# A change to a kernel

A Trainium2 kernel in raw Bass. Each change is traced through the code before it is run; then its result is given, and at the end why.

## The inputs

From the reference program:

~~~python
D_MODEL = 1024
BATCH = 1
SEQ = 256
DEPTH = 1
HEAD_DIM = 64
N_HEADS_A = D_MODEL // (2 * HEAD_DIM)
N_HEADS_B = D_MODEL // (2 * HEAD_DIM)
WIDTH_A = N_HEADS_A * HEAD_DIM
WIDTH_B = N_HEADS_B * HEAD_DIM
MIX_WIDTH = WIDTH_A + WIDTH_B
N_IDX_HEADS = 8
IDX_DIM = 64
TOPK_MAX = 256
D_FF = 2816
N_BUCKETS = 32
MAX_DISTANCE = 128
SPARSE_BLOCK = 32
SB_BLOCK = 128
N_SUBLAYERS = 3
N_MOD = 3 * N_SUBLAYERS
EPS = 1e-6
IN_SIZES = [WIDTH_A, WIDTH_A, WIDTH_A, N_IDX_HEADS * IDX_DIM, IDX_DIM, N_IDX_HEADS,
            WIDTH_B, WIDTH_B, WIDTH_B]
IN_COLS = sum(IN_SIZES)
IN_SPLITS = list(np.cumsum(IN_SIZES)[:-1])
DEPTH_2 = 2
N_A = DEPTH_2 // 2
N_B = DEPTH_2 - N_A
DIFF_HEADS = 8
DIFF_HEAD_DIM = 64
DIFF_V_DIM = 2 * DIFF_HEAD_DIM
DIFF_QK_WIDTH = DIFF_HEADS * 2 * DIFF_HEAD_DIM
DIFF_V_WIDTH = DIFF_HEADS * DIFF_V_DIM
MLA_HEADS = 8
MLA_NOPE = 128
MLA_ROPE = 64
MLA_V = 128
Q_LORA = 384
KV_LORA = 256
D_FF_2 = 4 * D_MODEL
ROPE_THETA = 10000.0
SUBLN_EPS = 1e-5
def setup_inputs(seed=0):
    out = dict(first_inputs(seed))
    for name, value in second_inputs(seed + 1).items():
        if name != "x":
            out[name + "_2"] = value
    return out
def setup_inputs(seed=0):
    import zlib
    import numpy as np
    out = dict(_drawn_inputs(seed))
    spreads = {}
    factors = {'g_out_b': 3.159,
     'attn_norm_g_2': 3.169,
     'lambda_q2_2': 8.0,
     'lambda_k2_2': 6.884,
     'subln_g_2': 4.569,
     'kv_in_norm_g_2': 8.0,
     'kv_norm_g_2': 8.0,
     'q_norm_g_2': 8.0,
     'mlp_norm_g_2': 2.743,
     'final_norm_g_2': 7.879,
     'lambda_q1_2': 6.194,
     'lambda_k1_2': 3.055}
    for name, (base, spread) in spreads.items():
        noise = np.random.default_rng([zlib.crc32(name.encode()), seed]).standard_normal(out[name].shape)
        drawn = base * np.exp(spread * noise) if base else spread * noise
        out[name] = __import__('jax').numpy.asarray(drawn.astype(out[name].dtype))
    for name, factor in factors.items():
        out[name] = (out[name] * factor).astype(out[name].dtype)
    return out
~~~

## The kernel

This version passes the check below. Parts that the changes do not touch are left out, as marked.

~~~python
from collections import Counter, namedtuple
from contextlib import ExitStack
import numpy as np
import concourse.bass as bass
from concourse import mybir
P = 128
D = 1024
T = 256
UW = 1024
CW = 2 * UW
NR = 5
NS = 5
# ... lines 13 to 15 left out
DFF = 2816
# ... lines 17 to 26 left out
COLS = {}
# ... lines 28 to 41 left out
LAST = 3
# ... lines 43 to 52 left out
    def spread(units, mods, wide=1.15):
        out, rest = [], [("ada", m) for m in mods for _ in range(8)]
# ... lines 55 to 62 left out
        units = []
# ... lines 64 to 69 left out
    rest = ffn("ffn0_", DFF // P, ("gate", "up"), 8)
# ... lines 71 to 89 left out
        self.at, self.free = at, []
# ... lines 91 to 95 left out
    def give(self, place, *free):
        place.free = list(free)
        if place in self.leaving:
            self.leaving.remove(place)
        else:
            self.items.append(place)
# ... lines 102 to 111 left out
    def add(self, part, when=lambda: True):
        self.waiting.append((part, when))
# ... lines 114 to 139 left out
        at, part = self.active.pop(0)
# ... lines 141 to 144 left out
        self.name, self.t, self.half = name, {}, {}
SHAPES = {}
def schedule():
# ... lines 148 to 151 left out
    def add(kind, **fields):
        key = (kind, *fields)
        if key not in SHAPES:
            SHAPES[key] = namedtuple("Step", ("kind", *fields))
        steps.append(SHAPES[key](kind, *fields.values()))
    def tick(name, n=1):
        counts[name] += n
        return name, counts[name]
    def stat(n=1):
        stats[0] += n
        assert stats[0] <= 400
        return stats[0] - n
# ... lines 164 to 168 left out
    banks = Places([Place(b) for b in range(4, 8)])
    fix = [Place(b) for b in range(4)]
# ... lines 171 to 191 left out
        free = [t for u in (2 * (n - NR), 2 * (n - NR) + 1) for t in raw_free.get(u, [])]
        add("load", chunk=n, free=latest(*free))
    def feed(until=None, limit=100):
        while not hold and limit and pos["unit"] < (until or len(stream)):
            limit -= 1
            n, w = pos["unit"], pos["split"]
            kind, m = stream[n]
            if kind == "ada":
                k = ada_count[m]
                ada_count[m] += 1
                ada_done[m, k] = tick("ada")
                raw_free[n] = [ada_done[m, k]]
                add("ada", chunk=n // 2, side=n % 2, m=m, k=k)
            elif kind == "pad":
                raw_free[n] = []
            else:
                if w >= NS and w - NS not in released:
                    return
                tick("hi")
                raw_free[n] = [tick("lo")]
                add("split", chunk=n // 2, side=n % 2, w=w, gains=gains_of(kind, m))
                pos["split"] += 1
            pos["unit"] += 1
            if n % 2:
                load_chunk()
    def one_unit():
        hold.clear()
        feed(limit=1)
        hold.append(0)
    def unit(name):
        feed()
        w = pos["used"]
        assert weights[w] == name and w < pos["split"], (weights[w], name)
        pos["used"] += 1
        return w
    def release(w):
        released.add(w)
        t = tick("used")
        assert t[1] == w + 1
        return t
    def block(b, at, w, parts, between=None):
# ... lines 233 to 240 left out
    def wide_block(b, w, parts, ks=range(8)):
        add("wide", b=b.at, free=b.free if ks[0] == 0 else [], w=w, ks=list(ks), ready=[parts.t[k] for k in ks],
            start=ks[0] == 0, stop=ks[-1] == 7, done="used" if ks[-1] == 7 else None)
    def last_units(names, meeting, cross, between=None, late=False):
        units, meets, done = [], [], [[None, None], [None, None]]
        order = [(n, 0, f) for n in range(LAST) for f in range(2)] + [(n, 1, f) for f in range(2) for n in range(LAST)]
        if not cross.halves:
            order = [(0, 0, 0), (0, 0, 1), (1, 0, 0), (1, 0, 1), (0, 1, 0), (2, 0, 0), (2, 0, 1), (1, 1, 0), (2, 1, 0),
                     (0, 1, 1), (1, 1, 1), (2, 1, 1)]
        if late:
            order = [(n, i, f) for n in range(LAST) for i in range(2) for f in range(2)]
        for n, i, f in order:
            if n == len(units):
                if n and between is not None:
                    between()
# ... lines 256 to 261 stand in the diff
            ends = "used" if (i, f) == (1, 1) else "acc" if n == LAST - 1 else None
            add("row", i=i, f=f, w=units[n], act=act, ready=ready, free=[], start=False, stop=n == LAST - 1, done=ends)
            if ends == "used":
                t = release(units[n])
            elif ends:
                t = tick("acc")
            if n == LAST - 1:
                done[i][f] = t
                if not cross.halves:
                    cross.part(i, f, t)
# ... lines 272 to 278 stand in the diff
            return (parts.name, k), parts.t[k]
        done, start = [[None, None], [None, None]], 0
        def unit_half(n, w, i, act, ready):
            last = n == len(names) - 1
            for f in range(2):
                ends = "used" if (i, f) == (1, 1) else "acc" if last else None
                add("row", i=i, f=f, w=w, act=act, ready=ready, free=fix[2 * i].free + fix[2 * i + 1].free if n == 0 else [],
                    start=n == 0, stop=last, done=ends)
                if ends == "used":
                    t = release(w)
                elif ends:
                    t = tick("acc")
# ... lines 291 to 311 stand in the diff
            meets = pair(chunks[n + m])
            if late and m == LAST - 1:
                hold.clear()
                feed(limit=2)
                hold.append(n)
            return meets
        for n in range(start, len(names)):
            if late and n == LAST or n == quiet:
                hold.append(n)
            if cross is not None and n == len(names) - LAST:
                hold.append(n)
                return last_units(names[n:], last_pair, cross, between, late)
            act, ready = pair(chunks[n])
            w = unit(names[n])
            for i in range(2):
# ... lines 327 to 332 stand in the diff
        return done
    def root(sums, after):
        v, r = stat(), stat()
        add("root", sums=sums, v=v, r=r, after=after, xv=tick("xv"))
        return r, tick("xr")
    def rstd(ssq, width, n, eps, after, eps_t=None):
# ... lines 339 to 341 left out
    def normed(src, dst, n, eps, after, eps_t=None):
# ... lines 343 to 352 left out
    def turn(at, chunks, after):
        held = [banks.take() for _ in range(chunks)]
        tok = {}
        for i in range(2):
            for c in range(chunks):
                add("turn", b=held[c].at, free=held[c].free, i=i, at=at + c * P, after=after[i])
                tok[c] = tick("turn")
        return [(held[c], tok[c]) for c in range(chunks)]
    def chunk_parts(parts, k, b, tk, s=None, s_t=None, give=True, at=0, mate=()):
        hi, lo = tick("phi"), tick("plo")
# ... lines 363 to 365 left out
        parts.t[k] = [lo]
# ... lines 367 to 375 left out
    def ada_columns(m, at, after=()):
        add("mod_add", m=m, at=at, ada=ada_done[m, 7], after=list(after))
        return tick("mod")
    def scale_columns(m, at, g, after=()):
# ... lines 380 to 390 left out
    def gate_back(k, slot, after=()):
        add("gate_back", k=k, slot=slot, sent=gate_sent[0], after=list(after))
        return f"gate{slot}", 16 * (1 + k // 2)
    class Crossing:
        halves = True
        def __init__(self, outs, slot=None, gate=None, table=None, factor=None):
# ... lines 397 to 403 stand in the diff
        def square_bank(self, i, f, after):
            add("x_square_bank", i=i, f=f, sums=self.q[i], after=after)
            return tick("xsq")
        def gated_bank(self, i, f, after):
            add("x_gated", i=i, f=f, slot=self.slot, after=after, gate=self.gate())
            self.gated[i, f] = tick("xg")
            return self.gated[i, f]
        def mean(self, i):
            self.r[i] = root(self.q[i], self.summed)
        def update(self, i, f):
            if f == 0:
                self.p[i] = stat(2)
            if self.slot is None:
                if self.factor is None:
                    add("x_add", i=i, f=f, after=self.done[i][f])
                else:
                    r, t_r = self.factor.r[i]
                    add("x_scaled_add", i=i, f=f, r=r, r_t=t_r, after=self.done[i][f])
                t = tick("xnew")
                fix[2 * i + f].free = [t]
            else:
                r, t_r = self.r[i]
                add("x_gated_add", i=i, f=f, r=r, r_t=t_r, after=self.gated[i, f])
                t = tick("xnew")
# ... lines 428 to 433 stand in the diff
            for i in range(2):
                for f in range(2):
                    t = self.square(i, f, 4 + 2 * i + f, self.p[i], self.new[i, f])
# ... lines 437 to 441 left out
                    self.r[i] = r, tick("xr")
                else:
                    add("inverse", sums=self.p[i], v=v, r=r, after=t, xv=tv)
# ... lines 445 to 478 stand in the diff
            parts.half[k, i] = hi, lo
            if i:
                parts.t[k] = latest(parts.half[k, 0][1], lo)
        def split(self, i, *pairs):
            for g in pairs:
                for n, (parts, scale, shift, after) in enumerate(self.outs):
                    hi, lo = tick("xhi"), tick("xlo")
                    add("x_split", parts=parts.name, i=i, g=g, after=self.z[n, i, g], hi=hi)
                    for k in (2 * g, 2 * g + 1):
                        parts.half[k, i] = hi, lo
                        if i:
                            parts.t[k] = latest(parts.half[k, 0][1], lo)
        def first(self, done):
# ... lines 492 to 494 left out
            self.summed = t = self.square_bank(0, 1, done[1])
            self.mean(0)
            fix[1].free = [self.gated_bank(0, 1, t)]
            if self.table is not None:
# ... lines 499 to 558 stand in the diff
        def part(self, i, f, tok):
            self.done.setdefault(i, {})[f] = tok
            self.update(i, f)
        def second(self, done):
            pass
        def finish_pairs(self, limit):
            held, tok = [banks.take() for _ in range(4)], {}
# ... lines 566 to 576 left out
        def finish(self, limit=100):
            four = [banks.take() for _ in range(4)]
            held = four + fix
# ... lines 580 to 611 left out
    def busy(n):
        b = banks.take()
        add("busy", b=b.at, free=b.free, n=n)
        banks.give(b, tick("busy"))
# ... lines 616 to 619 left out
        free = hid["free"].pop(s)
        sg, hm = tick("sg"), tick("hm")
# ... lines 622 to 628 left out
        hi, lo = tick("hhi"), tick("hlo")
# ... lines 630 to 636 left out
    def hidden_wide(j, gate, up, t_gate, t_up):
        s, m = j % hid["ring"], hid["work"] % 2
        hid["work"] += 1
        free = hid["free"].pop(s)
# ... lines 641 to 644 left out
        else:
            add("hidden_gated", gate=gate.at, up=up.at, t_gate=t_gate, t_up=t_up, m=m, copied=tick("lows", 2), free=hid[m],
                summed=tick("sums", 2), sg=tick("sg"))
            banks.give(gate, ("sums", counts["sums"] - 1))
            banks.give(up, ("sums", counts["sums"]))
        hm = tick("hm")
        hi, lo = tick("hhi"), tick("hlo")
# ... lines 652 to 654 left out
    def first_two(names, parts, lag):
        held, units = [banks.take(), banks.take()], [unit(n) for n in names]
        for step in range(8 + lag):
            for n, (b, w) in enumerate(zip(held, units)):
                k = step - lag * n
# ... lines 660 to 667 stand in the diff
            fix[2 * i].free = fix[2 * i + 1].free = [t]
            ts.append(t)
        def turned():
            now = {}
            for n in range(2):
                b = banks.take()
                tk = tick("rturn")
                free = hid["free"].pop(2 * n) + hid["free"].pop(2 * n + 1)
                hi, lo = tick("hhi"), tick("hlo")
                add("rows_turned", n=n, b=b.at, bank=b.free, rows=ts, full=tk, free=latest(*free), hi=hi)
                banks.give(b, lo)
                for c in range(2):
                    now[2 * n + c] = 2 * n + c, [lo]
            return now
        return turned
    def feed_forward(name, blocks, gated, parts, cross, extra=None, made=(), ahead=None, turned=None):
        now = dict(enumerate(made))
        hid["ring"] = 8 if gated else 5
        order = ffn_steps(blocks, len(made), 1 if gated else 2) if turned is None else ffn_steps(blocks, 4, 1, 2)
        for what, j in order[:-LAST]:
# ... lines 688 to 705 left out
            elif j not in now:
# ... lines 707 to 711 left out
                else:
                    held, ts = [], []
# ... lines 714 to 735 left out
    n1 = Chunks("n1")
    banks.items = [banks.items[n] for n in (3, 0, 1, 2)]
# ... lines 738 to 747 left out
    held = fix + [banks.take() for _ in range(4)]
    for b, names in zip(held[4:], ([], [("silu", 1)], [("silu", 2)], [])):
        b.free = names
# ... lines 751 to 753 left out
    for k in range(8):
# ... lines 755 to 760 left out
        lane = "pool" if 1 < k < 7 else "dve"
        hi, lo = tick("nhi"), tick("nlo" if lane == "dve" else "nlo_p")
        add("first_chunk", k=k, src=zs[k][0:2] if k == 0 else None, full=zs[k][3], cols=t_cols, z=tick("z0"), hi=hi, lane=lane)
        n1.t[k] = [hi, lo]
# ... lines 765 to 772 left out
        units = [unit(("ffn0_fg", k)), unit(("ffn0_fu", k))]
        order = by_column[k]
# ... lines 775 to 813 left out
    def modulations(now=False):
# ... lines 815 to 830 left out
        tk = tick("tab")
# ... lines 832 to 850 left out
    cross = Crossing([(n1, ("mod", 16), ("mod", 24), lambda: latest(got["sh1"], got["sc1"]))], 0, lambda: got["g0"], "ln")
# ... lines 852 to 854 left out
    t_q, born, rest = {}, {}, [2]
# ... lines 856 to 860 left out
        tk = tick("pt")
# ... lines 862 to 870 left out
        tk = tick("pv")
# ... lines 872 to 875 left out
    def index_part():
        t_s = [[], []]
        for hh in range(8):
# ... lines 879 to 882 left out
            t, ts = tick("relu"), [tick("score"), tick("score")]
# ... lines 884 to 906 left out
        b, tk = banks.take(), tick("spl")
# ... lines 908 to 918 left out
        b, tk = times_v(pt, "va", 64, 64 * hh, [t, t_va])
# ... lines 920 to 923 left out
    def stick_head(hh):
        blk = hh // 2
        b, tk = banks.take(), tick("stl")
# ... lines 927 to 931 left out
        b2, tk = banks.take(), tick("stc")
# ... lines 933 to 938 left out
        yield 3
        b, tk = times_v(lg, "vb", 64, 64 * hh, [t, t_vb])
        add("stick_out", hh=hh, b=b.at, full=tk)
# ... lines 942 to 948 stand in the diff
    for i in range(2):
        add("values", i=i, a=2 * i, b=2 * i + 1, a_t=done[i][0], b_t=done[i][1])
        t_va, t_vb = tick("va"), tick("vb")
        fix[2 * i].free, fix[2 * i + 1].free = [t_va], [t_vb]
# ... lines 953 to 961 left out
        tk = tick("ixt")
# ... lines 963 to 969 left out
        feed(limit=1)
# ... lines 971 to 985 left out
    def half_out(a, chunk, after, junk):
        ts = half_norms(a, after[-1], junk)
# ... lines 988 to 997 left out
    for hh in range(8):
        side.add(stick_head(hh), lambda hh=hh: ripe(12 + hh // 2, 16 + hh // 2))
    side.add(half_out(512, 4, t_b, 4096), lambda: len(t_b) == 8 and len(t_sel) == 2)
    side.add(half_out(0, 0, t_a, 5120), lambda: len(t_a) == 8 and 7 in o1.t)
    for hh in range(8):
        side.add(sparse_head(hh), lambda hh=hh: ripe(hh // 2, 4 + hh // 2) and sel_at and side.now >= sel_at[0] + 3)
# ... lines 1004 to 1008 left out
        tk = block(b, 0, unit(("in_t", j)), n1, side.nudge if n else rows_of_index)
# ... lines 1010 to 1024 left out
        side.step(False)
    units_done = [0]
    def during_out():
        units_done[0] += 1
# ... lines 1029 to 1035 stand in the diff
    add("lambda_load", after=("ixl", counts["ixl"]))
    cross = Crossing([(n1, ("cl", COLS["attn_g"]), None, list)], 0, lambda: got["g2"], "ln")
    feed_forward("ffn1_", DFF // P, True, n1, cross, modulations, (), other_gates, turned)
# ... lines 1039 to 1046 left out
        tk = tick("tabs")
# ... lines 1048 to 1055 left out
        at, t_tables = by
# ... lines 1057 to 1067 left out
    def during_v():
        turns.append(0)
        if len(turns) == 2:
            cross.norms()
# ... lines 1072 to 1078 stand in the diff
    tick("lexp")
    for i in range(2):
        r, t_r = cross.r[i]
        add("diff_values", i=i, r=r, r_t=t_r, full=done[i])
# ... lines 1083 to 1087 left out
    def diff_head(hh):
        parts, held = [], [banks.take(), banks.take()]
# ... lines 1090 to 1105 left out
        b, tk = times_v(pt, "vd", P, P * hh, [t, *t_vd])
# ... lines 1107 to 1116 left out
        tk = tick("dot")
# ... lines 1118 to 1122 left out
    halves = []
# ... lines 1124 to 1126 left out
    for hh in range(8):
        side.add(diff_head(hh), lambda hh=hh: ripe(hh, 8 + hh) and (hh < 6 or len(halves) > 1))
# ... lines 1129 to 1131 left out
    for hh in range(8):
# ... lines 1133 to 1144 left out
    cross = Whole([(n1, ("cl", COLS["mlp_g"]), None, list)])
# ... lines 1146 to 1154 left out
    cross, was = Whole([(n1, None, None, list)], factor=cross), cross
# ... lines 1156 to 1166 left out
    def low_norm(name, width, at):
        ts = []
# ... lines 1169 to 1180 left out
        parts, per, width, at = widths_kv[name]
# ... lines 1182 to 1199 left out
    tk = block(b, 0, unit(("dkr", 0)), n1)
# ... lines 1201 to 1218 left out
    feed(limit=1)
# ... lines 1220 to 1222 left out
    done = rows_times([("ukv", k) for k in range(2)], range(2), ckv)
# ... lines 1224 to 1231 left out
        b, tk = banks.take(), tick("ltl")
# ... lines 1233 to 1242 left out
        b, tk = banks.take(), tick("pv")
# ... lines 1244 to 1248 left out
    rest[0] = 4
    born.clear()
    for hh in range(8):
        side.add(latent_head(hh), lambda hh=hh: hh in t_qn and ripe(8 + hh, hh // 2))
    units, pend = [], None
# ... lines 1254 to 1287 left out
    cross = Whole([(n1, ("cl", COLS["mlp_g"] + 8), None, list)])
# ... lines 1289 to 1327 left out
        self.tmp = sb("tmp", [P, 2, D])
# ... lines 1329 to 1333 left out
        self.hm = sb("hm", [P, 2, T])
# ... lines 1335 to 1343 left out
        self.st = sb("st", [P, 400])
# ... lines 1345 to 1368 left out
        self.rows = self.arena[:, 10752:11776].rearrange("p (i w) -> p i w", i=2)
# ... lines 1370 to 1374 left out
    def bank(self, b):
        return self.pacc[:, b, :] if b < 4 else self.psum[b - 4][:, :]
    def const(self, name, rows=P):
# ... lines 1378 to 1384 left out
    def stat(self, at, n=1):
        return self.st[:, at:at + n]
# ... lines 1387 to 1390 left out
    def unit(self, w, a, b):
        return self.whi[:, w % NS, a:b], self.wlo[:, w % NS, a:b]
# ... lines 1393 to 1410 left out
    def tokens(self, what, k, i):
        return tuple(a[:, i * P:(i + 1) * P] for a in self.chunk(what, k))
    def pair(self, what, g, i):
        hi, lo = {"n1": (self.nhi, self.nlo)}[what]
        return hi[:, 2 * g:2 * g + 2, i * P:i * P + P], lo[:, 2 * g:2 * g + 2, i * P:i * P + P]
LOHI = (slice(0, 64), slice(64, 128))
def half(f):
    return slice(512 * f, 512 * f + 512)
# ... lines 1419 to 1424 left out
    for st in steps:
# ... lines 1426 to 1441 left out
def tensor_program(nc, q, S, m, steps):
# ... lines 1443 to 1455 left out
    for f in range(2):
        mul(m.bank(4 + f), one_row, crow[:, half(f)], True, True).then_inc(S["acc"], 1)
    mul(m.bank(6), one_row, crow[:, 0:512], True, True)
    mul(m.bank(6), one_row, crow[:, 0:512], True, True).then_inc(S["busy"], 1)
    q.wait_ge("const", 16)
    q.wait_ge("idr", 1)
    for st in steps:
        kind = st.kind
        if kind == "first_rows":
            for c in range(8):
                for i in range(2):
                    q.wait_ge(*(("arow", 1) if i else ("xrow", 1)))
                    o = m.bank(c // 2)[:, (c % 2) * T + i * P:(c % 2) * T + i * P + P]
                    t = e.transpose(o, m.tmp[:, i, c * P:(c + 1) * P], ident)
                    if i:
                        t.then_inc(S["xt"], 1)
        elif kind == "first_blocks":
            x = m.chunk("n1", st.k)
            for four in range(4):
                some = st.order[4 * four:4 * four + 4]
                passes = [(p, jn) for jn in some for p in ((0, 0), (1, 0), (0, 1))]
                if st.k == 0:
                    passes = [(p, jn) for p in ((0, 0), (0, 1), (1, 0)) for jn in some]
                for n, ((a, c), (j, u)) in enumerate(passes):
# ... lines 1480 to 1486 left out
                    if n == 11 and (j, u) == [jn for jn in st.order if jn[1] == u][-1]:
                        t.then_inc(S["used"], 1)
        elif kind == "first_last":
            x = m.chunk("n1", st.k)
            for u, w in enumerate(st.units):
                for a, c in ((0, 0), (1, 0), (0, 1)):
# ... lines 1493 to 1496 left out
                    if last and st.j == 7:
                        t.then_inc(S["used"], 1)
# ... lines 1499 to 1521 left out
        elif kind == "row":
            q.wait_ge("lo", st.w + 1)
            q.room(st.free)
            q.room(st.ready)
            t = thrice(m.bank(2 * st.i + st.f), m.tokens(*st.act, st.i), m.unit(st.w, 512 * st.f, 512 * st.f + 512), st.start, st.stop)
# ... lines 1527 to 1534 stand in the diff
                    if n == 0:
                        q.room(st.free[f])
                    t = mul(m.bank(2 * st.i + f), x[a], m.unit(st.w, 512 * f, 512 * f + 512)[b], st.start and n == 0)
# ... lines 1538 to 1557 left out
        elif kind == "index_block":
# ... lines 1559 to 1563 left out
            t.then_inc(S["used"], 1)
# ... lines 1565 to 1570 left out
        elif kind == "turn":
            q.wait_ge(*st.after)
            q.room(st.free)
            e.transpose(m.bank(st.b)[:, st.i * P:(st.i + 1) * P], m.tmp[:, st.i, st.at:st.at + P], ident).then_inc(S["turn"], 1)
        elif kind == "x_turn":
            q.wait_ge(*st.after)
            q.room(st.free)
            rows = {"h": m.h, "tmp": m.tmp}[st.src]
# ... lines 1579 to 1581 left out
            t.then_inc(S["xt"], 1)
        elif kind == "w_turn":
# ... lines 1584 to 1587 left out
            if st.i:
                t.then_inc(S["xt"], 1)
        elif kind == "rows_turned":
            q.room(st.bank)
            for i in range(2):
                q.wait_ge(*st.rows[i])
# ... lines 1594 to 1597 left out
        elif kind == "busy":
# ... lines 1599 to 1601 left out
            t.then_inc(S["busy"], 1)
        elif kind == "masks":
            q.wait_ge("late", 16)
# ... lines 1605 to 1711 left out
def scalar_program(nc, q, S, m, steps, d):
# ... lines 1713 to 1719 left out
    for st in steps:
# ... lines 1721 to 1747 left out
        elif kind == "columns":
            if st.k:
# ... lines 1750 to 1755 left out
                q.wait_ge(*st.scale)
                e.activation(m.mod[:, k:k + 1], m.adac[:, 8 + k:9 + k], ACT.Identity, bias=m.mod[:, 40 + k:41 + k],
                             scale=m.factor(("cl", COLS["g_pre"] + k))).then_inc(S["cols"], 1)
        elif kind == "first_chunk":
# ... lines 1760 to 1764 left out
            e.activation(z, src, ACT.Identity, bias=m.mod[:, 8 + k:9 + k], scale=m.mod[:, k:k + 1]).then_inc(S["z0"], 1)
# ... lines 1766 to 1780 left out
        elif kind == "hidden_gated":
# ... lines 1782 to 1786 left out
            q.wait_ge("sums", st.summed[1] - 1)
# ... lines 1788 to 1792 left out
        elif kind == "gated_rows":
            q.wait_ge(*st.gate_t)
            e.activation(m.rows[:, st.i, :], m.bank(st.gate), ACT.Silu).then_inc(S["rsilu"], 1)
# ... lines 1796 to 1828 left out
                e.preload_act_table_set("natural_log_exp_and_others")
            else:
                e.preload_act_table(ACT.Silu)
        elif kind == "x_first":
            q.wait_ge(*st.full)
            q.room(st.after)
            o = m.bank(st.b)[:, st.k * P:(st.k + 1) * P]
            hi, z = m.tokens(st.parts, st.k, st.i)[0], m.zs[:, st.k, st.i * P:st.i * P + P]
            for out, done in ((hi, "xah"), (z, "xz")):
                if st.shift is None:
                    t = copy(out, o, scale=m.factors(st.scale, st.k))
                else:
                    t = e.activation(out, o, ACT.Identity, bias=m.factors(st.shift, st.k), scale=m.factors(st.scale, st.k))
# ... lines 1842 to 1853 left out
        elif kind == "write":
            q.wait_ge(*st.r_t)
            q.wait_ge(*st.a)
            a = m.tmp[:, st.i, 0:512]
            copy(a, a, scale=m.stat(st.r)).then_inc(S["wa"], 1)
            q.wait_ge(*st.sent_a)
            e.dma_start(d["out"][st.i * P:(st.i + 1) * P, 0:512], a).then_inc(S[f"out{2 * st.i}"], 16)
        elif kind == "late_constants":
            e.dma_start(m.cst[:, NEARLY:NCONST], d["const"][:, NEARLY:NCONST]).then_inc(S["late"], 16)
# ... lines 1863 to 1874 left out
        elif kind == "masks":
            q.wait_ge("late", 16)
            for c in range(3):
                copy(m.causalr[:, c, :], m.const("causal"), scale=float(c != 1)).then_inc(S["masks"], 1)
                copy(m.strictr[:, c, :], m.const("strict"), scale=float(c != 1)).then_inc(S["masks"], 1)
# ... lines 1880 to 1888 left out
        elif kind == "table_flip":
            q.wait_ge(*st.full)
            copy(m.table[:, half(st.n)], m.bank(st.b)).then_inc(S["tabc"], 1)
# ... lines 1892 to 1902 left out
        elif kind == "index_keys":
            q.wait_ge(*st.full)
            q.wait_ge("columns", 16)
            copy(m.kiT, m.bank(st.b)[:, 0:T], scale=m.factor(("cl", COLS["kidx_g"]))).then_inc(S["ki"], 1)
        elif kind == "projected":
# ... lines 1908 to 1911 left out
            elif g == 3:
                copy(m.qbT[:, n, :], o, scale=0.125).then_inc(S["qka"], 1)
# ... lines 1914 to 1979 left out
def vector_program(nc, q, S, m, steps):
    e = q.e
    ident = m.const("ident")
    def times(o, a, s):
        return e.tensor_scalar(o, a, s, None, ALU.mult)
    def low(o, a, hi):
        return e.tensor_tensor(o, a, hi.bitcast(F32), ALU.subtract)
    for st in steps:
# ... lines 1988 to 2014 left out
        elif kind in ("root", "inverse"):
# ... lines 2016 to 2027 left out
        elif kind == "columns":
            if st.k == 0:
                q.wait_ge(*st.shift)
                e.tensor_tensor(m.mod[:, 8:9], m.adac[:, 0:1], m.cl[:, COLS["b_ada"]:COLS["b_ada"] + 1], ALU.add).then_inc(S["cols0"], 1)
                q.wait_ge(*st.scale)
# ... lines 2033 to 2043 left out
            e.tensor_tensor(m.hm[:, st.m, :], m.sg[:, st.m, :], m.bank(b)[:, at:at + T], ALU.mult).then_inc(S["hm"], 1)
        elif kind == "hidden_square":
# ... lines 2046 to 2048 left out
            q.wait_ge(*st.summed)
            e.scalar_tensor_tensor(u, u, 0.0, u, ALU.max, ALU.mult).then_inc(S["hm"], 1)
        elif kind == "hidden_gated":
# ... lines 2052 to 2055 left out
            q.wait_ge(*st.summed)
            e.tensor_tensor(m.hm[:, st.m, :], m.sg[:, st.m, :], m.ul[:, st.m, :], ALU.mult).then_inc(S["hm"], 1)
# ... lines 2058 to 2061 left out
        elif kind == "gated_rows":
            q.wait_ge(*st.silu)
            q.wait_ge(*st.up_t)
            rows = m.rows[:, st.i, :]
            e.tensor_tensor(rows, rows, m.bank(st.up), ALU.mult).then_inc(S["rgate"], 1)
# ... lines 2067 to 2070 left out
        elif kind == "part":
# ... lines 2072 to 2074 left out
            if st.scale:
                e.scalar_tensor_tensor(lo, o, m.factor(st.scale), hi.bitcast(F32), ALU.mult, ALU.subtract).then_inc(S["plo"], 1)
            else:
                low(lo, o, hi).then_inc(S["plo"], 1)
        elif kind == "normed":
            q.wait_ge(*st.after)
            i, at = st.dst
            times(m.tmp[:, i, at:at + st.n], m.bank(st.src[0])[:, 0:st.n], m.stat(st.r)).then_inc(S["nrm"], 1)
        elif kind == "diagonal":
            q.wait_ge(*st.after)
            q.room(st.free)
            times(m.dg[:, st.i, :], ident, m.stat(st.r)).then_inc(S["dg"], 1)
        elif kind == "x_gated":
# ... lines 2088 to 2090 left out
            e.tensor_tensor(m.tmp[:, st.i, w], m.bank(2 * st.i + st.f), m.gates[:, st.slot, w], ALU.mult).then_inc(S["xg"], 1)
# ... lines 2092 to 2095 left out
        elif kind in ("x_scaled_add", "x_gated_add"):
            q.wait_ge(*st.r_t)
            q.wait_ge(*st.after)
            o = m.h[:, st.i, half(st.f)]
            a = m.bank(2 * st.i + st.f) if kind == "x_scaled_add" else m.tmp[:, st.i, half(st.f)]
            e.scalar_tensor_tensor(o, a, m.stat(st.r), o, ALU.mult, ALU.add).then_inc(S["xnew"], 1)
# ... lines 2102 to 2108 stand in the diff
            hi, lo = m.tokens(st.parts, st.k, st.i)
            low(lo, m.zs[:, st.k, st.i * P:st.i * P + P], hi).then_inc(S["xlo"], 1)
        elif kind == "x_scaled" and st.lane == "dve":
# ... lines 2112 to 2128 left out
        elif kind == "final":
# ... lines 2130 to 2132 left out
            e.tensor_tensor(m.tmp[:, st.i, w], m.h[:, st.i, w], m.fg[:, w], ALU.mult).then_inc(S["fin"], 1)
        elif kind == "write":
            q.wait_ge(*st.r_t)
            q.wait_ge(*st.b)
            b = m.tmp[:, st.i, 512:1024]
            times(b, b, m.stat(st.r)).then_inc(S["wb"], 1)
# ... lines 2139 to 2151 left out
        elif kind == "masks":
            q.wait_ge("late", 16)
# ... lines 2154 to 2156 left out
        elif kind == "index_scaled":
            q.wait_ge(*st.after)
            rows = m.bank(st.b)[:, 0:T].rearrange("p (i c) -> p i c", i=2)
            for i in range(2):
                twice = m.tmp[:, i, 0:P].rearrange("p (c d) -> p c d", c=2)
                times(twice, rows[:, i:i + 1, 0:64].to_broadcast([P, 2, 64]), m.stat(st.r + i)).then_inc(S["kdup"], 1)
            times(m.stat(st.wi, 16).rearrange("p (i c) -> p i c", i=2), rows[:, :, 64:72], 512.0 ** -0.5).then_inc(S["wi"], 1)
        elif kind == "projected":
            g, n, o = st.j // 4, st.j % 4, m.bank(st.b)[:, 0:T]
            if g in (0, 2, 4):
# ... lines 2167 to 2169 left out
                times(to[LOHI[1], 2 * n + 1, :], o[LOHI[1], :], 0.125 if g == 0 else 1.0).then_inc(S["qkd"], 1)
# ... lines 2171 to 2188 left out
        elif kind == "select":
# ... lines 2190 to 2193 left out
            ends = m.selr[:, a + n - P:a + n]
# ... lines 2195 to 2311 left out
    for st in steps:
# ... lines 2313 to 2337 left out
        S = {name: ctx.enter_context(nc.semaphore("s_" + name)) for name in SEMAPHORES}
# ... lines 2339 to 2383 left out
    src = {}
# ... lines 2385 to 2465 left out
~~~

## The check

Each version is built for the chip and then run in the instruction-level simulator with its race detector on. The run must end, and the outputs must be finite and agree with the reference within bounds. A version can fail by a data race, a semaphore race, a deadlock, NaN or inf, wrong values, a read of memory that it has not written, or a refusal by the build. The simulator fills memory that was never written with NaN and refuses most reads of bytes that still belong to an earlier tile. The race detector takes semaphore waits and drains, with what follows from them, as order. Queue order serves between TensorE's matmuls and transposes, except in the row-tile case below; on another engine it does not order a compute instruction's write after an earlier compute instruction's read, whatever the distance. It also counts as data races, when nothing orders them, two engines on one PSUM bank and 32-partition quadrant, reads included; two matmuls from different row tiles of one tiling mode into one bank and quadrant; and two Pool instructions in which different Q7 cores both read or both write the same 16 partitions, the cores being counted from each operand's start partition. A wait on an engine's compute instruction covers its earlier compute instructions. Most reads of SBUF or PSUM bytes last written under another tensor's name are refused, padding included.

## Change 1, to the kernel above

~~~diff
--- before.py
+++ after.py
@@ -256,6 +256,8 @@
                 units.append(unit(names[n]))
                 if n == len(meets):
                     meets.append(meeting(n))
+            if cross.halves and (n, i, f) == (LAST - 1, 1, 1):
+                cross.ahead(done[1][0])
             if late and (n, i, f) in ((0, 1, 0), (1, 0, 0)):
                 meets.append(meeting(n + 1))
             act, ready = meets[n]
@@ -272,7 +274,7 @@
                 elif (i, f) == (0, 1):
                     cross.first(done[0])
         cross.second(done[1])
-    def rows_times(names, chunks, parts, beside=None, cross=None, between=None, lead=None, late=False, quiet=None):
+    def rows_times(names, chunks, parts, beside=None, cross=None, between=None, lead=None, rest=None, late=False, quiet=None):
         def pair(k):
             while k not in parts.t:
                 side.step()
@@ -291,21 +293,8 @@
                 if last:
                     done[i][f] = t
         if lead is not None:
-            units, start = [], 3
-            for i in range(2):
-                for n in range(start):
-                    if i == 0:
-                        units.append(unit(names[n]))
-                    k, w = chunks[n], units[n]
-                    hi, lo = parts.half[k, i]
-                    late_x = n == 0
-                    add("passes", i=i, w=w, act=(parts.name, k), hi=hi, lo=lo, late_x=late_x, start=n == 0,
-                        free=[fix[2 * i + f].free for f in range(2)] if n == 0 else [[], []], done="used" if i else None)
-                    if i:
-                        release(w)
-                        feed()
-                    elif n == 1:
-                        lead()
+            lead(names, chunks)
+            start = 3
             if beside:
                 beside()
         def last_pair(m):
@@ -327,6 +316,8 @@
                 unit_half(n, w, i, act, ready)
                 if between is not None:
                     between()
+            if rest and n == start:
+                rest()
             if beside:
                 beside()
             feed()
@@ -397,7 +388,7 @@
             self.outs, self.slot, self.gate, self.table, self.factor = outs, slot, gate, table, factor
             self.q, self.p, self.r, self.held, self.z = {}, {}, {}, {}, {}
             self.done, self.rows, self.gated, self.new = {}, {}, {}, {}
-            self.v, self.free, self.early = {}, outs and outs[0][2] is None, {}
+            self.v, self.free, self.early, self.row = {}, outs and outs[0][2] is None, {}, {}
         def square(self, i, f, n, sums, after):
             add("x_square", i=i, f=f, n=n, sums=sums, after=after)
             return tick("xsq")
@@ -428,6 +419,7 @@
             self.new[i, f] = t
             if self.free:
                 self.rows.setdefault(i, []).append(t)
+                self.row[i, 2 * f] = self.row[i, 2 * f + 1] = t
             else:
                 self.summed = self.square(i, f, 4 + 2 * i + f, self.p[i], t)
         def norms(self, roots=True):
@@ -445,34 +437,35 @@
                     self.r[i] = r, tick("xi")
         def ends(self, i):
             self.r[i] = root(self.p[i], self.summed)
-        def scale(self, i):
+        def scale(self, i, *pieces):
             r, t = self.r[i]
-            self.rows[i] = []
-            for f in range(2):
-                add("x_rows", i=i, f=f, r=r, r_t=t, after=self.new[i, f])
-                self.rows[i].append(tick("xrow"))
-        def turn(self, i):
-            self.held[i] = []
-            for g in range(4):
+            for a, n in pieces:
+                add("x_rows", i=i, a=a, n=n, r=r, r_t=t, after=self.new[i, a // 512])
+                t_row = tick("xrow")
+                for g in range(a // T, (a + n) // T):
+                    self.row[i, g] = t_row
+        def turn(self, i, *pairs):
+            for g in pairs:
                 b = banks.take()
-                add("x_turn", src="h" if self.free else "tmp", i=i, g=g, b=b.at, free=b.free, after=self.rows[i][g // 2])
-                self.held[i].append((b, tick("xt")))
+                add("x_turn", src="h" if self.free else "tmp", i=i, g=g, b=b.at, free=b.free, after=self.row[i, g])
+                self.held[i, g] = b, tick("xt")
         def scaled(self, i, *pairs, lane="act"):
             for g in pairs:
-                b, tk = self.held[i][g]
+                b, tk = self.held[i, g]
                 for n, (parts, scale, shift, after) in enumerate(self.outs):
                     z = tick("xz" if lane == "act" else "xzd")
                     add("x_scaled", i=i, g=g, b=b.at, full=tk, scale=scale, shift=shift, after=after(), lane=lane)
                     self.z[n, i, g] = z
                 banks.give(b, z)
-        def first_chunks(self, i):
-            b, tk = self.held[i][0]
+        def first_chunks(self, i, *chunks):
             (parts, scale, shift, after), = self.outs
-            for k in range(2):
+            for k in chunks:
+                b, tk = self.held[i, k // 2]
                 hi, z = tick("xah"), tick("xz")
                 add("x_first", parts=parts.name, i=i, k=k, b=b.at, full=tk, scale=scale, shift=shift, after=after())
                 self.early[i, k] = hi, z
-            banks.give(b, z)
+                if k % 2:
+                    banks.give(b, z)
         def low_chunk(self, i, k):
             parts, (hi, z), lo = self.outs[0][0], self.early[i, k], tick("xlo")
             add("x_low", parts=parts.name, i=i, k=k, hi=hi, z=z)
@@ -499,60 +492,107 @@
                 add("table", name=self.table)
             self.update(0, 0)
             self.update(0, 1)
+        def ahead(self, done):
+            if self.free:
+                self.q[1] = stat(2)
+                t = self.square_bank(1, 0, done)
+                fix[2].free = [self.gated_bank(1, 0, t)]
+                one_unit()
+                self.turn(0, 0, 1)
+                self.first_chunks(0, 0, 1)
+                self.low_chunk(0, 0)
         def second(self, done):
-            self.q[1] = stat(2)
             if self.free:
-                for f in range(2):
-                    t = self.square_bank(1, f, done[f])
-                    fix[2 + f].free = [self.gated_bank(1, f, t)]
-                self.summed = t
+                self.first_chunks(0, 2)
+                t = self.gated_bank(1, 1, done[1])
+                self.summed = self.square_bank(1, 1, t)
+                fix[3].free = [self.summed]
+                self.low_chunk(0, 1)
+                self.low_chunk(0, 2)
                 self.mean(1)
-                self.turn(0)
-                self.first_chunks(0)
-                self.scaled(0, 1, 2, 3)
-                self.low_chunk(0, 0)
-                self.low_chunk(0, 1)
-                self.split(0, 1)
+                self.first_chunks(0, 3)
                 self.update(1, 0)
                 self.update(1, 1)
-                self.split(0, 2, 3)
-                one_unit()
                 return
+            self.q[1] = stat(2)
             t = self.gated_bank(1, 0, done[0])
-            u = self.square_bank(1, 1, done[1])
-            v = self.square_bank(1, 0, t)
-            fix[2].free = [v]
+            t = self.square_bank(1, 0, t)
+            fix[2].free = [t]
             self.ends(0)
-            self.scale(0)
+            self.scale(0, (0, 256), (256, 256))
+            self.summed = u = self.square_bank(1, 1, done[1])
+            self.mean(1)
             fix[3].free = [self.gated_bank(1, 1, u)]
-            self.summed = v
-            self.mean(1)
-            busy(10)
-            self.turn(0)
-            self.first_chunks(0)
-            self.scaled(0, 1)
+            busy(8)
+            self.turn(0, 0, 1)
+            self.first_chunks(0, 0, 1)
+            self.update(1, 0)
             self.low_chunk(0, 0)
-            self.update(1, 0)
+            self.update(1, 1)
             self.low_chunk(0, 1)
-            self.update(1, 1)
-            self.scaled(0, 2, 3)
-            self.split(0, 1)
+            self.scale(0, (512, 512))
+            self.first_chunks(0, 2)
             self.ends(1)
-            self.scale(1)
+            self.scale(1, (0, 256), (256, 256))
+            self.low_chunk(0, 2)
             one_unit()
-        def lead(self):
-            self.turn(1)
-            self.first_chunks(1)
-            self.scaled(1, 1)
-            self.low_chunk(1, 0)
+        def lead(self, names, chunks):
+            parts, units = self.outs[0][0], [unit(name) for name in names[0:2]]
+            hh, hl, lh = (0, 0), (0, 1), (1, 0)
+            def passes(n, i, *order):
+                k, w = chunks[n], units[n]
+                hi, lo = parts.half[k, i]
+                begins, ends = n == 0 and order[0] == hh, (n, i) in used and order[-1] == used[n, i]
+                add("passes", i=i, w=w, act=(parts.name, k), hi=hi, lo=lo, order=order, start=begins,
+                    free=[fix[2 * i + f].free for f in range(2)] if begins else [[], []], done="used" if ends else None)
+                if ends:
+                    release(w)
+            used = {(0, 1): lh, (1, 1): lh, (2, 1): lh}
+            passes(0, 0, hh, hl, lh)
+            passes(1, 0, hh, hl, lh)
+            self.turn(0, 2, 3)
+            units.append(unit(names[2]))
+            if self.free:
+                passes(2, 0, hh, lh)
+                self.turn(1, 0)
+                self.first_chunks(1, 0, 1)
+                self.low_chunk(0, 3)
+                self.low_chunk(1, 0)
+                passes(2, 0, hl)
+                passes(0, 1, hh, hl, lh)
+            else:
+                self.turn(1, 0)
+                self.first_chunks(1, 0, 1)
+                passes(2, 0, hh, lh)
+                self.low_chunk(1, 0)
+                passes(0, 1, hh, hl)
+                passes(2, 0, hl)
+                passes(0, 1, lh)
             self.low_chunk(1, 1)
-            self.scaled(1, 2, 3, lane="dve")
+            if not self.free:
+                self.first_chunks(0, 3)
+                self.scale(1, (512, 512))
+                self.low_chunk(0, 3)
+            self.turn(1, 1)
+            one_unit()
+            self.first_chunks(1, 2, 3)
+            self.low_chunk(1, 2)
+            self.low_chunk(1, 3)
+            passes(1, 1, hh, hl, lh)
+            passes(2, 1, hh, hl, lh)
+            self.scaled(0, 2)
+            one_unit()
+            self.scaled(0, 3)
+            self.turn(1, 2)
+            self.split(0, 2)
+            self.scaled(1, 2)
+            self.split(1, 2)
+            self.split(0, 3)
+        def rest(self):
+            self.turn(1, 3)
+            self.scaled(1, 3)
+            self.split(1, 3)
             hold.clear()
-            feed(limit=1)
-            self.split(1, 1)
-            if not self.free:
-                self.split(0, 2, 3)
-            self.split(1, 2, 3)
             feed()
     class Whole(Crossing):
         halves = False
@@ -660,8 +700,8 @@
                 if 0 <= k < 8:
                     wide_block(b, w, parts, [k])
         return held, [release(w) for w in units]
-    def rows_first(name, parts, lead):
-        done, ts = rows_times([(name + "r", k) for k in range(8)], range(8), parts, lead=lead), []
+    def rows_first(name, parts, cross):
+        done, ts = rows_times([(name + "r", k) for k in range(8)], range(8), parts, lead=cross.lead, rest=cross.rest), []
         for i in range(2):
             add("gated_rows", i=i, gate=2 * i, up=2 * i + 1, gate_t=done[i][0], up_t=done[i][1], silu=tick("rsilu"))
             t = tick("rgate")
@@ -942,7 +982,7 @@
         t = tick("outb")
         banks.give(b, t)
         t_b.append(t)
-    done = rows_times([("in_v", k) for k in range(8)], range(8), n1, modulations, lead=cross.lead, quiet=6)
+    done = rows_times([("in_v", k) for k in range(8)], range(8), n1, modulations, lead=cross.lead, rest=cross.rest, quiet=6)
     t_slot = ("xg", counts["xg"])
     for r_ in rooms.items:
         r_.free = latest(*(t for k in range(8) for t in n1.t[k]))
@@ -1029,7 +1069,7 @@
         modulations(units_done[0] == 5)
     cross = Crossing([(n1, ("mod", 0), ("mod", 8), lambda: latest(got["sh2"], got["sc2"]))], 1, lambda: got["g1"], "silu")
     rows_times([("out", k) for k in OUT_ORDER], OUT_ORDER, o1, during_out, cross, side.nudge)
-    turned = rows_first("ffn1_", n1, cross.lead)
+    turned = rows_first("ffn1_", n1, cross)
     def other_gates():
         while todo:
             modulations(True)
@@ -1072,7 +1112,7 @@
             by_r[:] = diagonals_of(cross)
         elif len(turns) == 4:
             by_r[:] = scaled_tables(by_r, 10752)
-    done = rows_times([("v", k) for k in range(8)], range(8), n1, during_v, lead=cross.lead)
+    done = rows_times([("v", k) for k in range(8)], range(8), n1, during_v, lead=cross.lead, rest=cross.rest)
     add("lambda", ls=stat(2), le=stat(2), nl=stat(1))
     lam_at = stats[0] - 1
     t_nl = tick("lam", 4)
@@ -1527,8 +1567,8 @@
             if st.done:
                 t.then_inc(S[st.done], 1)
         elif kind == "passes":
-            x, order = m.tokens(*st.act, st.i), ((0, 0), (0, 1), (1, 0)) if st.late_x else ((0, 0), (1, 0), (0, 1))
-            for n, (a, b) in enumerate(order):
+            x = m.tokens(*st.act, st.i)
+            for n, (a, b) in enumerate(st.order):
                 q.wait_ge(*(st.lo if a else st.hi))
                 q.wait_ge("lo" if b else "hi", st.w + 1)
                 for f in range(2):
@@ -2102,7 +2142,8 @@
         elif kind == "x_rows":
             q.wait_ge(*st.r_t)
             q.wait_ge(*st.after)
-            times(m.tmp[:, st.i, half(st.f)], m.h[:, st.i, half(st.f)], m.stat(st.r)).then_inc(S["xrow"], 1)
+            w = slice(st.a, st.a + st.n)
+            times(m.tmp[:, st.i, w], m.h[:, st.i, w], m.stat(st.r)).then_inc(S["xrow"], 1)
         elif kind == "x_low":
             q.wait_ge(*st.hi)
             q.wait_ge(*st.z)
~~~

### Trace

1. The hunks, in order.
 - `last_units`: adds `cross.ahead(done[1][0])` at step (2,1,1), before that row matmul.
 - `rows_times` signature and lead block: a `rest` argument; the three lead units move into `lead(names, chunks)`.
 - `rows_times` loop: `rest()` runs after unit n = 3.
 - `Crossing.__init__` and `update`: new dict `self.row[i, g]`.
 - `scale`, `turn`, `scaled`, `first_chunks`: take pieces, pairs or chunks; `held` is keyed (i, g).
 - `ahead`, `second`, `lead`, `rest`: reordered; stats `q[1]`, banks 4 to 7, `fix[2]`, `fix[3]`, tokens xg, xsq, xt, xah, xz, xlo.
 - `rows_first` and three call sites: pass `cross` or `rest`.
 - `passes` on TensorE: the order comes from `st.order`.
 - `x_rows` on VectorE: slice `st.a : st.a + st.n` instead of a half.

2. `ahead` placement. For non-late halves the order ends (0,1,0),(1,1,0),(2,1,0),(0,1,1),(1,1,1),(2,1,1). `done[1][0]` is set at (2,1,0), and `cross.first(done[0])` ran at (2,0,1), so `row[0,0]` and `row[0,1]` exist through `update(0,0)`. The late order also puts (2,1,0) before (2,1,1). The new transposes wait on xnew of row half 0, which does not need the (2,1,1) matmul. No cycle follows.

3. PSUM in `ahead`: `square_bank(1, 0, done)`, then `gated_bank(1, 0, t)`. ScalarE reads bank 2 after acc, and VectorE after xsq. The matmul (2,1,1) writes bank 3, another bank. The Trainium skill's PSUM page puts collisions at bank × quadrant, so these stay apart. In `second` for the free crossing, `t = self.gated_bank(1, 1, done[1])` and the square waits on `t`; bank 3 is also serial, and `fix[3].free` is the last reader.

4. Stats for `mean(1)`: is `self.summed` the later square in each case? Free: `summed` is square (1,1), queued after square (1,0). Otherwise: `ends(0)` runs before `self.summed = u`, so it uses the value that `update(0, 1)` left; `mean(1)` then uses `u`, and square (1,0) precedes it on the queue. By the stated rule, a wait on an engine's compute instruction covers its earlier compute ones. Closed.

5. `x_rows` pieces: (0,256) sets row 0, (256,256) sets row 1, (512,512) sets rows 2 and 3 by `range(a // T, (a + n) // T)`. `after=self.new[i, a // 512]` names half 0 or 1 correctly. The write to tmp follows the `x_gated_add` that read it, through xnew. Every `turn` finds its `row` entry: in the non-free crossing (1,0) and (1,1) come from `second`, (1,2) and (1,3) from the scale inside `lead`.

6. Banks, non-free. Supposing first-in-first-out from A,B,C,D: `busy` uses A; pairs (0,0) and (0,1) take B and C; B returns after chunk 1. In `lead`, (0,2) and (0,3) take D and A, and (1,0) takes B, so four are out. B returns after `first_chunks(1, 0, 1)` and C after chunk 3. Then (1,1) takes one and gives it back, (0,2) and (0,3) return, and (1,2) is taken and returned. The maximum is four. The free crossing holds fewer. Closed by count; the body of `take` is left out.

7. Lead tokens and passes. `half[2,0]` comes from `low_chunk(0, 2)`, `half[0,1]` from `low_chunk(1, 0)`, `half[1,1]` and `half[2,1]` from their low chunks, all emitted before use. `begins` is true once per i, on the hh pass of n = 0; the split-off `passes(0, 1, lh)` has `start` false, so it accumulates. Releases come in unit order 0, 1, 2, which meets `t[1] == w + 1`. Chunks 4 and 5 get `parts.t` from `split(1, 2)` and chunks 6 and 7 from `rest` at n = 3, before `pair(4)` and `pair(6)`. Weight slots: with five units split at the start of the last three, names[0] and names[1] stand ready, and one `one_unit` serves names[2] unless the stream has an ada entry there; the stream lines are left out.

8. `first_chunks` on new chunks. Previously it ran `for k in range(2)` on `self.held[i][0]`, so k was only 0 or 1. Now `first_chunks(0, 2)`, `first_chunks(0, 3)` and `first_chunks(1, 2, 3)` emit `x_first` with k = 2 and 3 and `b` from `held[i, 1]`. The ScalarE handler is printed and not in the diff:
 `o = m.bank(st.b)[:, st.k * P:(st.k + 1) * P]`
 For k = 0 and 1 this is columns 0:128 and 128:256. For k = 2 it is 256:384, for k = 3 it is 384:512. Does pair g = 1 sit there?

9. Where `x_turn` puts a pair. Its three placement lines are left out, and the diff does not touch them. One step transposes a pair g (two 128-column chunks of `rows`) into one bank of 512 fp32 columns, and g runs 0 to 3. An absolute column `2 * g * P` would be 512 for g = 2 and 768 for g = 3, past the 2 KiB bank that the Trainium skill's PSUM page gives. A pair therefore needs a bank-local place, and g = 0 is at 0:256 since the passing code reads k = 0 and 1 there. The natural reading is that every pair fills 0:256. A layout by `g % 2` would rescue k = 2 and 3 but is not indicated anywhere printed.

10. What `x_first` then reads. `q.wait_ge(*st.full)` orders it after the transposes, and the bank is held, so nothing races. Columns 256:512 of banks 4 to 7 hold old contents: banks 4, 5 and 6 were filled at full width at the start (`mul(m.bank(4 + f), one_row, crow[:, half(f)]...`, `mul(m.bank(6), ... crow[:, 0:512]...`), and projection, busy and turn work reuses all four later. The bytes have the same tensor name, so they are stale, most likely finite, and not refused.

11. Effect. `n1` chunks 2 and 3, 256 of the 1024 features, get hi and zs from unrelated data for both token halves; `x_low` computes lo from the same zs, so the error is consistent. These chunks feed in_v, ffn1 and v after every halves crossing, and the later readers of `n1` in each phase. Nothing rewrites chunks 2 and 3 before the readers of `n1` in a phase have read them. The error is of order one and no bound would absorb it.

12. Remaining places. `x_low` uses `m.tokens(st.parts, st.k, st.i)` and zs at `st.k`, right for any k. `scaled` on lane act increments xz in queue order together with `x_first`. `ahead` writes zs and `n1` before the last row matmul; earlier `n1` readers precede the xt wait on TensorE's queue, while any aliasing of zs is in left-out lines.

13. Weighing: the bank column in step 8 is met on every schedule. Orders, banks and tokens close in steps 2 to 7; the weight count of step 7 and the placement of step 9 rest partly on left-out lines. The forecast is a run that ends with finite, wrong outputs.

Verdict before the run: it gives wrong values (chance of passing: 8 in 100).

### Result

The version produced NaN or inf.

~~~text
NonfiniteError: hm has 8205 nonfinite elements, 25.0396728515625%
~~~

## Trying a fix

Step 8 found it: `x_first` indexes its bank by absolute `st.k`, so chunks 2 and 3 read columns 256:512 of a pair's bank. Those stale values, likely unbounded, reach ffn1's `hm`: 8205 nonfinite elements, 25.04% of one 128 by 256 slice. A bank-local column is needed.

~~~diff
--- before.py
+++ after.py
@@ -1873,5 +1873,5 @@
             q.wait_ge(*st.full)
             q.room(st.after)
-            o = m.bank(st.b)[:, st.k * P:(st.k + 1) * P]
+            o = m.bank(st.b)[:, (st.k % 2) * P:(st.k % 2 + 1) * P]
             hi, z = m.tokens(st.parts, st.k, st.i)[0], m.zs[:, st.k, st.i * P:st.i * P + P]
             for out, done in ((hi, "xah"), (z, "xz")):
~~~

With `st.k % 2`, chunks 2 and 3 read columns 0:256 of the bank that holds pair 1, while chunks 0 and 1 keep their columns. No wait, token or bank count changes. The placement in `x_turn` is left out, and the early stop may have hidden a race in the reordered `ahead`, `second` or `lead`. Steps 2 to 7 found those orders closed, so a pass is likely. Chance of passing: 84 in 100.

The patched version passed the check.

The run confirms that bank-local columns cure the fault; the patched version was not run on a chip. One line changes, no order is added, and nothing of the change is given up. The try's "ffn1's `hm`" is a guess: the message names no block.

## Why change 1 failed

An index into a pair's bank must count from the start of that pair. The old `first_chunks` ran `for k in range(2)` on `self.held[i][0]`, so the absolute chunk number and the place in the bank were the same number, and that protected the read in `x_first`. The placement lines of `x_turn` are left out; the passing run bears out that pair 1 lies at 0:256. Whether the leftovers were already nonfinite, or grew on the way, no printed line settles. A chip would be harmed as well, because the code addresses the wrong columns there too.

The trace in hindsight. Steps 8 and 9 reached the cause. The miss is in step 11, which said "The error is of order one". Neither bounded anything. Step 10 cited the full-width fills of banks 4, 5 and 6 at the start, but these say nothing of what later work left in columns 256:512, and for bank 7 it cited only later reuse.

The printed code already showed products downstream: `hidden_gated` multiplies `m.sg` by `m.ul`, and `gated_rows` multiplies as well, so an unbounded input can grow. That made a nonfinite result a live alternative to the finite, wrong outputs forecast in step 13, though the printed lines do not decide between them. The weight count that step 7 left open did no harm: the patched version leaves it as it was and passes.

To carry over. When a helper is widened from the first pair of chunks to later pairs, check each handler that uses the chunk index as an offset inside the pair's own bank. Where such a read lands on leftover PSUM, do not forecast finite values unless the code bounds what was left there.
